# Transformer stack with indexed and differential attention, convolution and PEER expert layers

A Trainium2 kernel in raw Bass, and a series of changes to it. Each change is traced through the code, then its result is given.

One block holds five instruction streams. The sync engine streams 72 weight tiles through a two-slot ring, the tensor engine puts projections, scores and transposes into eight PSUM banks, and the scalar and vector engines evaluate activations, norms and softmaxes from those banks. In each PEER layer the pool engine gathers 128 expert rows per query, tile by tile, into the eight-slot `g_ring`; the vector engine takes dot products, the scalar engine builds `diag` matrices from the gated results, and the tensor engine sums the weighted rows. The differential attention runs 16 items, two row tiles by eight heads, as a software pipeline over trips `n`, followed by a per-row normalisation in `d_o` and `d_o2`. Large phase buffers share one `arena` tensor, and counted semaphores, with `link` and `settle` inside an engine, order the accesses.

## The inputs

The reference program's inputs, by name, type and shape:

~~~text
x: float32 [1, 256, 1024]
meta_tokens: float32 [16, 1024]
attn_norm: float32 [2, 1024]
mlp_norm: float32 [2, 1024]
mlp_w1: float32 [2, 1024, 4096]
mlp_w2: float32 [2, 4096, 1024]
a_w_in: float32 [1, 1024, 2120]
a_q_gain: float32 [1, 64]
a_k_gain: float32 [1, 64]
a_w_out: float32 [1, 1024, 1024]
kv_norm: float32 [1024]
kv_w: float32 [1024, 2064]
kv_f_bias: float32 [16]
kv_k_gain: float32 [64]
b_w_q: float32 [1, 1024, 1024]
b_q_gain: float32 [1, 64]
b_w_out: float32 [1, 1024, 1024]
c_2: float32 [1, 1024]
ada_w_2: float32 [2, 2, 1024, 3072]
ada_b_2: float32 [2, 2, 3072]
ln_g_2: float32 [2, 2, 1024]
ln_b_2: float32 [2, 2, 1024]
conv_w_in_2: float32 [1, 1024, 3072]
conv_w_2: float32 [1, 3, 1024]
conv_w_out_2: float32 [1, 1024, 1024]
attn_w_qkv_2: float32 [1, 1024, 3072]
attn_lambda_2: float32 [1, 4, 64]
attn_subln_g_2: float32 [1, 128]
attn_w_o_2: float32 [1, 1024, 1024]
peer_w_q_2: float32 [2, 1024, 2048]
peer_sub_keys_2: float32 [2, 2, 128, 128]
peer_u_2: float32 [2, 16384, 1024]
peer_v_2: float32 [2, 16384, 1024]
~~~

## The kernel

This version passes the check below. Parts that the changes do not touch are left out, as marked.

~~~python
import math
from contextlib import ExitStack
import numpy as np
import concourse.bass as bass
from concourse import mybir
F32 = mybir.dt.float32
U32 = mybir.dt.uint32
ALU = mybir.AluOpType
ACT = mybir.ActivationFunctionType
AX = mybir.AxisListType
P = 128
D = 1024
KC = D // P
SEQ = 256
N_META = 16
T = SEQ + N_META
FF = 4 * D
HD = 64
HEADS = 16
TILE_N = 512
CPT = TILE_N // P
EPS = 1e-6
LN_EPS = 1e-5
NEG = -1.0e30
GONE = -3.0e38
TOPK = 64
IDX_HEADS = 8
ALPHA = (2.0 * 2) ** 0.25
LAM_INIT = 0.8 - 0.6 * math.exp(-0.3)
A_HEADS = 8
PEER_HEADS = 8
PEER_KEYS = 128
PK = 16
N_EXPERTS = PEER_KEYS * PEER_KEYS
SLOTS = PEER_HEADS * PK
RING = 8
GRP = 4
ROWS = [(0, N_META), (N_META, P), (N_META + P, P)]
G_KI, G_QI, G_KV, G_Q = 0, 1, 2, 3
G_AOUT = 5
G_W1 = [7, 32]
G_W2 = [15, 40]
G_F, G_BK, G_BV, G_BQ, G_BOUT = 23, 24, 26, 28, 30
G_CONV, G_COUT = 48, 54
G_QKV, G_WO = 60, 66
G_PQ = [56, 68]
N_TILES = 72
VEC = {}
def _vec_layout():
    at = 0
    for name, n in (("attn_norm", 16), ("mlp_norm", 16), ("kv_norm", 8), ("ln_g", 32), ("ln_b", 32),
                    ("ada_b", 96), ("gain_q", 2), ("gain_k", 2), ("gain_bk", 1), ("gain_bq", 1),
                    ("conv_w", 24), ("c", 8), ("f_bias", 1), ("eps", 5)):
        VEC[name] = (at, n)
        at += n
    return at
N_VEC = _vec_layout()
TAB = {}
def _tab_layout():
    at = 0
    for name, n in (("ident", P), ("ones", T), ("ones_mean", P), ("block32", P), ("block64", P), ("cos", T),
                    ("sin", T), ("causal", T), ("iota16", PK), ("negsel", 16), ("zeros", P)):
        TAB[name] = (at, n)
        at += n
    return at
N_TAB = _tab_layout()
def build(nc, xT_in, w_stream, ada_w, tab_in, vec_in, alibi_in, subkeys, experts, lam_in, subln_in, out):
    ctx = ExitStack()
    with ctx:
        def sb(name, shape, dt=F32):
            return ctx.enter_context(nc.sbuf_tensor(name, shape, dt))
        def sem(name):
            return ctx.enter_context(nc.semaphore(name))
# ... lines 74 to 83 left out
        ARENA = 33 * 1024
        arena = sb("arena", [P, ARENA])
        banks = [ctx.enter_context(nc.psum_tensor(f"bank{i}", [P, TILE_N], F32)) for i in range(8)]
# ... lines 87 to 106 left out
        FIRST = first.at[0]
        sqT = first(KC, T)
        ATT = first.at[0]
# ... lines 110 to 147 left out
        RINGN = RING * 2 * D
        g_ring = arena[:, 0:RINGN].rearrange("p (r n) -> p r n", r=RING)
        peer = carve(RINGN)
        pqT = peer(16, SEQ)
        hrow = peer(2, D)
        sc = peer(16, PEER_KEYS)
        cand = peer(PEER_HEADS, PK * PK)
        eq = cand.rearrange("p h (i j) -> p h i j", i=PK)
        frow = peer(D)
        diag = peer(RING, P)
        sv = peer(16, PK)
        si = peer(16, PK, dt=U32)
        sif = peer(16, PK)
        ts_ = peer(PEER_HEADS, PK)
        pos = peer(PEER_HEADS, PK, dt=U32)
        posi = peer(PEER_HEADS, PK, dt=U32)
        posf = peer(PEER_HEADS, PK)
        e0 = peer(PEER_HEADS, PK)
        e1 = peer(PEER_HEADS, PK)
        gate = peer(2, SLOTS)
# ... lines 168 to 213 left out
        def table(name):
            at, n = TAB[name]
            return tab[:, at:at + n]
        def vcol(name, i=0, n=1):
            at, _ = VEC[name]
            return vec[:, at + i:at + i + n]
# ... lines 220 to 226 left out
        lin_done = sem("lin_done")
        sq_ready, ss_ready, rt_ready, hn_ready = sem("sq_ready"), sem("ss_ready"), sem("rt_ready"), sem("hn_ready")
        res_done = sem("res_done")
        dve_seq, act_seq, pool_seq = sem("dve_seq"), sem("act_seq"), sem("pool_seq")
        ki_roped, wi_ready, qi_roped, v_ready = sem("ki_roped"), sem("wi_ready"), sem("qi_roped"), sem("v_ready")
        pair_sq, pair_ss, pair_rt, pair_done = sem("pair_sq"), sem("pair_ss"), sem("pair_rt"), sem("pair_done")
        logit_done, logit_relu, logit_used = sem("logit_done"), sem("logit_relu"), sem("logit_used")
        mask_ready = sem("mask_ready")
        s_done, sm_done, nmx_done, exp_done = sem("s_done"), sem("sm_done"), sem("nmx_done"), sem("exp_done")
        pt_done, pt_copied, pv_done = sem("pt_done"), sem("pt_copied"), sem("pv_done")
        o_copied, ot_done, ot_copied = sem("o_copied"), sem("ot_done"), sem("ot_copied")
        relu_done, h1_done = sem("relu_done"), sem("h1_done")
        fz_done, fln_done, c_ready = sem("fz_done"), sem("fln_done"), sem("c_ready")
        ada_landed = [sem(f"ada_landed{s}") for s in range(4)]
        silu_done, ada_summed, ada_red, ada_ready = sem("silu_done"), sem("ada_summed"), sem("ada_red"), sem("ada_ready")
        mod_ready, xa_ready = sem("mod_ready"), sem("xa_ready")
        conv_copied, conv_z, conv_ready = sem("conv_copied"), sem("conv_z"), sem("conv_ready")
        xn_ready, mean_done, xc_done, sq2_done, var_done, rt2_done, ln_done = (
            sem("xn_ready"), sem("mean_done"), sem("xc_done"), sem("sq2_done"), sem("var_done"), sem("rt2_done"),
            sem("ln_done"))
        hrow_done, hrow_copied, pq_copied, sk_done, sc_copied, sc_used = (
            sem("hrow_done"), sem("hrow_copied"), sem("pq_copied"), sem("sk_done"), sem("sc_copied"), sem("sc_used"))
        ts_shift, ts_exp, idx_ready, idx_staged = sem("ts_shift"), sem("ts_exp"), sem("idx_ready"), sem("idx_staged")
        slot_open = sem("slot_open")
        g_landed = [sem(f"g_landed{r}") for r in range(RING)]
        slot_used = [sem(f"slot_used{r}") for r in range(RING)]
        dot_done, gelu_done, w_ready, diag_ready, f_done, f_copied, ft_done = (
            sem("dot_done"), sem("gelu_done"), sem("w_ready"), sem("diag_ready"), sem("f_done"),
            sem("f_copied"), sem("ft_done"))
        d_qk, d_v, d_s, d_smd, d_nm, d_exp, d_ad, d_ptd, d_ptc, d_pvd, d_oc, d_sqd, d_ssd, d_rtd, d_on = (
            sem("d_qk"), sem("d_v"), sem("d_s"), sem("d_smd"), sem("d_nm"), sem("d_exp"), sem("d_ad"), sem("d_ptd"),
            sem("d_ptc"), sem("d_pvd"), sem("d_oc"), sem("d_sqd"), sem("d_ssd"), sem("d_rtd"), sem("d_on"))
        lam_sum, lam_exp, lam_ready = sem("lam_sum"), sem("lam_exp"), sem("lam_ready")
        z_pad = sem("z_pad")
        out_done = sem("out_done")
        items_a = [(r, i) for r in range(3) for i in range(HEADS)]
        items_b = [(r, i) for r in (1, 2) for i in range(HEADS)]
        items_all = [(0, n, r, i) for n, (r, i) in enumerate(items_a)] + [(1, n, r, i) for n, (r, i) in enumerate(items_b)]
        items_d = [(r, h) for r in range(2) for h in range(A_HEADS)]
        def head_of(layer, i):
            return (i % 4) * 4 + i // 4 if layer == 0 else i
        block = ctx.enter_context(nc.Block())
        @block.sync
        def _(sp):
            sp.dma_start(xT[:, :, :], xT_in).then_inc(const_landed, 16)
            sp.dma_start(tab[:, :], tab_in).then_inc(const_landed, 16)
            sp.dma_start(vec[:, :], vec_in).then_inc(const_landed, 16)
            for s in range(2):
                sp.dma_start(wring[:, s], w_stream[s]).then_inc(w_landed[s], 16)
            sp.dma_start(alibi[:, :, :], alibi_in).then_inc(const_landed, 16)
            with sp.Fori(1, N_TILES // 2) as p:
                for s in range(2):
                    sp.wait_ge(lin_done, p * (2 * CPT) + (s - 1) * CPT)
                    sp.dma_start(wring[:, s], w_stream[2 * p + s]).then_inc(w_landed[s], 16)
            sp.wait_ge(ln_done, 4 * KC)
            sp.dma_start(out, x2).then_inc(out_done, 16)
            sp.wait_ge(out_done, 16)
        @block.gpsimd
        def _(pool):
            for s in range(4):
                pool.dma_start(ada_ring[:, s], ada_w[s]).then_inc(ada_landed[s], 16)
            pool.wait_ge(silu_done, 1)
            def ada_chunk(p, s, load):
                n = 4 * p + s
                pool.wait_ge(ada_landed[s], 16 * p + 16)
                nc.gpsimd.tensor_tensor(ada_prod, ada_ring[:, s], c_silu[:, :].unsqueeze(2).to_broadcast([P, KC, P]),
                                        ALU.mult).then_inc(pool_seq, 1)
                pool.wait_ge(pool_seq, 4 * n + 1)
                if load:
                    pool.dma_start(ada_ring[:, s], ada_w[4 * p + s + 4]).then_inc(ada_landed[s], 16)
                nc.gpsimd.tensor_tensor(ada_prod[:, 0:4], ada_prod[:, 0:4], ada_prod[:, 4:8],
                                        ALU.add).then_inc(pool_seq, 1)
                pool.wait_ge(pool_seq, 4 * n + 2)
                nc.gpsimd.tensor_tensor(ada_prod[:, 0:2], ada_prod[:, 0:2], ada_prod[:, 2:4],
                                        ALU.add).then_inc(pool_seq, 1)
                pool.wait_ge(pool_seq, 4 * n + 3)
                nc.gpsimd.tensor_tensor(ada_acc[:, bass.ds(n, 1)].rearrange("p a n -> p (a n)"), ada_prod[:, 0],
                                        ada_prod[:, 1], ALU.add).then_inc(pool_seq, 1)
                pool.wait_ge(pool_seq, 4 * n + 4)
            with pool.Fori(0, 23) as p:
                for s in range(4):
                    ada_chunk(p, s, True)
            for s in range(4):
                ada_chunk(23, s, False)
            pool.sem_inc(ada_summed, 1)
            for layer in range(2):
                for t in range(2):
                    pool.wait_ge(idx_ready, 2 * layer + t + 1)
                    if t == 0:
                        pool.wait_ge(xa_ready, 2 * layer + 2)
                    base = SLOTS * (2 * layer + t)
                    def gather8(k, b, wait_used):
                        n = base // RING + b
                        nc.gpsimd.tensor_copy(idx8[:, b], idx[:, t, bass.ds(k * (2 * RING) + b * RING, RING)]).then_inc(
                            idx_staged, 1)
                        rounds = k * 2 + n
                        pool.wait_ge(idx_staged, rounds + 1)
                        pool.sem_inc(slot_open, 1)
                        for r in range(RING):
                            if wait_used:
                                pool.wait_ge(slot_used[r], rounds)
                                pool.sem_inc(slot_open, 1)
                            pool.indirect_dma_start(
                                g_ring[:, r], None, experts[layer],
                                bass.IndirectOffsetOnAxis(idx8[:, b, r:r + 1], 0)).then_inc(g_landed[r], 16)
                    gather8(0, 0, base > 0)
                    gather8(0, 1, True)
                    with pool.Fori(1, SLOTS // RING // 2) as k:
                        gather8(k, 0, True)
                        gather8(k, 1, True)
        @block.tensor
        def _(pe):
            mm = nc.tensor.matmul
            def tile_landed(g):
                pe.wait_ge(w_landed[g % 2], 16 * (g // 2 + 1))
            def chunk(g, c, dst, rhs, inc=1):
                for kc in range(KC):
                    last = mm(dst, wring[:, g % 2, kc, c * P:(c + 1) * P], rhs(kc), start=kc == 0, stop=kc == KC - 1)
                last.then_inc(lin_done, inc)
            def rows(g, c0, n, dst, lhs, inc):
                for kc in range(KC):
                    last = mm(dst, lhs(kc), wring[:, g % 2, kc, c0:c0 + n], start=kc == 0, stop=kc == KC - 1)
                if inc:
                    last.then_inc(lin_done, inc)
            def norm_sums(i, n0):
                pe.wait_ge(sq_ready, i + 1)
                for kc in range(KC):
                    last = mm(banks[4][:, 0:T - n0], ones[:, 0:P], sqT[:, kc, n0:T], start=kc == 0, stop=kc == KC - 1)
                last.then_inc(ss_ready, 1)
            def attention(layer):
# ... lines 357 to 359 left out
                def scores(n):
# ... lines 361 to 363 left out
                    if n >= 4 or layer:
                        pe.wait_ge(sm_done, base + n - 3)
                    bank = banks[2 + n % 4][0:nq, 0:w]
                    if layer == 0:
                        j, g = i // 4, slice(32 * (i % 4), 32 * (i % 4) + 32)
                        mm(bank, qA[g, 2 * j, q0:w], kA[g, 0, 0:w], start=True, stop=False)
                        mm(bank, qA[g, 2 * j + 1, q0:w], kA[g, 1, 0:w], start=False, stop=True).then_inc(s_done, 1)
                    else:
                        g = slice(64 * (i % 2), 64 * (i % 2) + 64)
# ... lines 373 to 376 left out
                def turn(n):
                    r, i = items[n]
                    q0, nq = ROWS[r]
                    pe.wait_ge(exp_done, base + n + 1)
                    if n >= 2 or layer:
                        pe.wait_ge(pt_copied, base + n - 1)
                    for kt in range(r + 1):
                        k0, nk = ROWS[kt]
                        last = nc.tensor.transpose(banks[6 + n % 2][0:nk, kt * P:kt * P + nq],
                                                   att_p[0:nq, n % 4, k0:k0 + nk], ident[0:nq, 0:nq])
                    last.then_inc(pt_done, 1)
                def values(n):
                    r, i = items[n]
                    q0, nq = ROWS[r]
                    pe.wait_ge(pt_copied, base + n + 1)
                    if i == 0 and (r != items[0][0] or layer):
                        pe.wait_ge(o_copied, tiles0 + r - items[0][0])
# ... lines 394 to 400 left out
                N = len(items)
# ... lines 402 to 418 left out
            def out_proj(g0, n, rhs, done0):
                for g in (g0, g0 + 1):
                    tile_landed(g)
                    for c in range(CPT):
                        if g > g0:
                            pe.wait_ge(res_done, done0 + c + 1)
                        chunk(g, c, banks[c][:, 0:n], rhs)
# ... lines 426 to 485 left out
            def pair_sums(n):
                pe.wait_ge(pair_sq, n + 1)
                if n >= 2:
                    pe.wait_ge(pair_rt, n - 1)
                mm(banks[4 + n % 2][:, 0:T], table("block32"), sq_pair[:, n % 2, 0], start=True, stop=False)
                mm(banks[4 + n % 2][:, 0:T], table("block32"), sq_pair[:, n % 2, 1], start=False,
                   stop=True).then_inc(pair_ss, 1)
# ... lines 493 to 534 left out
            def chunk_sums(n):
                w = T if n < 8 else SEQ
                pe.wait_ge(pair_sq, 5 + n + 1)
                if n >= 2:
                    pe.wait_ge(pair_rt, 5 + n - 1)
                mm(banks[4 + n % 2][:, 0:w], table("block64"), sq_k[:, n % 2, 0:w], start=True,
                   stop=True).then_inc(pair_ss, 1)
# ... lines 542 to 565 left out
            pe.wait_ge(pair_done, 5 + 16)
            pe.wait_ge(c_ready, 1)
            attention(1)
            pe.wait_ge(ot_copied, 10)
# ... lines 570 to 576 left out
            def layer_norm(i):
                pe.wait_ge(xn_ready, (8, 24, 32, 48)[i])
                for kc in range(KC):
                    last = mm(banks[4][:, 0:SEQ], table("ones_mean"), xnT[:, kc], start=kc == 0, stop=kc == KC - 1)
                last.then_inc(mean_done, 1)
                pe.wait_ge(sq2_done, i + 1)
                for kc in range(KC):
                    last = mm(banks[5][:, 0:SEQ], table("ones_mean"), sq2T[:, kc], start=kc == 0, stop=kc == KC - 1)
                last.then_inc(var_done, 1)
            def peer_layer(layer):
# ... lines 587 to 614 left out
                for t in range(2):
                    base = SLOTS * (2 * layer + t)
                    acc = [banks[2 * t], banks[2 * t + 1]]
                    for b in range(2):
                        mm(acc[b][:, :], table("zeros"), hrow[:, t, b * TILE_N:(b + 1) * TILE_N], start=True, stop=False)
                    with pe.Fori(0, SLOTS // RING) as k:
                        for r in range(RING):
                            pe.wait_ge(diag_ready, k * RING + (base + r + 1))
                            for b in range(2):
                                last = mm(acc[b][:, :], diag[:, r], g_ring[:, r, D + b * TILE_N:D + (b + 1) * TILE_N],
                                          start=False, stop=False)
                            last.then_inc(slot_used[r], 1)
                    for b in range(2):
                        last = mm(acc[b][:, :], table("zeros"), hrow[:, t, b * TILE_N:(b + 1) * TILE_N], start=False,
                                  stop=True)
                    last.then_inc(f_done, 1)
                    for c in range(KC):
                        if c % 4 == 0:
                            pe.wait_ge(f_copied, 4 * layer + 2 * t + c // 4 + 1)
                            if t == 0 and c == 0:
                                pe.wait_ge(sc_copied, 8 * layer + 8)
                        last = nc.tensor.transpose(banks[4 + 2 * t + c // 4][:, (c % 4) * P:(c % 4 + 1) * P],
                                                   frow[:, c * P:(c + 1) * P], ident)
                        if c % 4 == 3:
                            last.then_inc(ft_done, 1)
            pe.wait_ge(mod_ready, 8)
            h2 = lambda kc: hT[:, kc, 0:SEQ]
# ... lines 642 to 704 left out
            N = len(items_d)
# ... lines 706 to 732 left out
        def _(act):
            af = nc.scalar.activation
            seq = [0]
            def link(ins):
                seq[0] += 1
                ins.then_inc(act_seq, 1)
                act.wait_ge(act_seq, seq[0])
            def norm_root(i, n0):
                if i:
                    act.wait_ge(res_done, 8 * i)
                af(sqT[:, :, n0:T], xT[:, :, n0:T], ACT.Square).then_inc(sq_ready, 1)
                act.wait_ge(ss_ready, i + 1)
                af(rt[:, 0, 0:T - n0], banks[4][:, 0:T - n0], ACT.Sqrt, scale=1.0 / D,
                   bias=vcol("eps", 0)).then_inc(rt_ready, 1)
# ... lines 747 to 770 left out
                def two(p, s, wait):
                    for c in range(CPT):
                        act.wait_ge(lin_done, p * (2 * CPT) + (CPT * (g0 + s) + c + 1))
                        if wait:
                            act.wait_ge(h1_done, p * (2 * CPT) + (32 * layer + CPT * (s - 1) + c + 1))
                        af(relu_buf[:, c, 0:n], banks[c][:, 0:n], ACT.Relu).then_inc(relu_done, 1)
# ... lines 777 to 786 left out
            def pair_squares(n, g, b):
                act.wait_ge(lin_done, CPT * g + b + 1)
                if n >= 2:
                    act.wait_ge(pair_ss, n - 1)
                link(af(sq_pair[:, n % 2, 0], banks[b][:, 0:T], ACT.Square))
                act.wait_ge(lin_done, CPT * g + b + 2)
                af(sq_pair[:, n % 2, 1], banks[b + 1][:, 0:T], ACT.Square).then_inc(pair_sq, 1)
            def pair_root(n, w, scale, eps):
                act.wait_ge(pair_ss, n + 1)
                if n >= 2:
                    act.wait_ge(pair_done, n - 1)
                af(rt[:, n % 2, 0:w], banks[4 + (n % 2 if n < 5 else (n - 5) % 2)][:, 0:w], ACT.Sqrt, scale=scale,
                   bias=vcol("eps", eps)).then_inc(pair_rt, 1)
# ... lines 800 to 822 left out
            link(af(fz[0:16, 1], banks[0][0:16, 0:T], ACT.Abs, bias=vcol("f_bias")[0:16]))
            af(fz[0:16, 0], banks[0][0:16, 0:T], ACT.Identity, bias=vcol("f_bias")[0:16]).then_inc(fz_done, 1)
            link(af(fz[0:16, 2], fz[0:16, 1], ACT.Exp, scale=-1.0))
            af(fz[0:16, 2], fz[0:16, 2], ACT.Ln, bias=ones[0:16, 0:1]).then_inc(fln_done, 1)
            def chunk_square(n, g, c, w):
                act.wait_ge(lin_done, CPT * g + c + 1)
                if n >= 2:
                    act.wait_ge(pair_ss, 5 + n - 1)
                af(sq_k[:, n % 2, 0:w], banks[c][:, 0:w], ACT.Square).then_inc(pair_sq, 1)
            def chunk_roots(g0, n0, w, scale, eps):
                for x in range(8):
                    chunk_square(n0 + x, g0 + x // CPT, x % CPT, w)
                    if x >= 1:
                        pair_root(5 + n0 + x - 1, w, scale, eps)
                pair_root(5 + n0 + 7, w, scale, eps)
# ... lines 838 to 847 left out
            def layer_norm(i):
                act.wait_ge(xc_done, i + 1)
                af(sq2T[:, :, :], xnT[:, :, :], ACT.Square).then_inc(sq2_done, 1)
                act.wait_ge(var_done, i + 1)
                af(rt[:, 0, 0:SEQ], banks[5][:, 0:SEQ], ACT.Sqrt, bias=vcol("eps", 2)).then_inc(rt2_done, 1)
            def peer_layer(layer):
                for t in range(2):
                    for b in range(2):
                        act.wait_ge(hrow_done, 4 * layer + 2 * t + b + 1)
                        nc.scalar.copy(hrow[:, t, b * TILE_N:(b + 1) * TILE_N], banks[4 + 2 * t + b][:, :]).then_inc(
                            hrow_copied, 1)
                for c in range(16):
                    act.wait_ge(lin_done, CPT * G_PQ[layer] + c + 1)
                    nc.scalar.copy(pqT[:, c], banks[c % CPT][:, 0:SEQ]).then_inc(pq_copied, 1)
                for t in range(2):
# ... lines 863 to 868 left out
                    if t == 0:
                        act.wait_ge(ts_shift, 2 * layer + t + 1)
                        af(ts_, ts_, ACT.Exp).then_inc(ts_exp, 1)
                act.wait_ge(ts_shift, 2 * layer + 2)
                af(ts_, ts_, ACT.Exp).then_inc(ts_exp, 1)
                for t in range(2):
                    base = SLOTS * (2 * layer + t)
                    def step(k, q, lag):
                        if q is not None:
                            act.wait_ge(dot_done, k * RING + (base + GRP * q + GRP))
                            af(gel8[:, GRP * q:GRP * q + GRP], act8[:, GRP * q:GRP * q + GRP], ACT.Gelu).then_inc(gelu_done, 1)
                        if lag is not None:
                            kk, qq, reuse = lag
                            act.wait_ge(w_ready, kk * (RING // GRP) + (base // GRP + qq + 1))
                            for r in range(GRP * qq, GRP * qq + GRP):
                                if reuse:
                                    act.wait_ge(slot_used[r], kk + base // RING)
                                nc.scalar.mul(diag[:, r], ident, w8[:, r:r + 1]).then_inc(diag_ready, 1)
                    first = base > 0
                    step(0, 0, None)
                    step(0, 1, (0, 0, first))
                    step(1, 0, (0, 1, first))
                    step(1, 1, (1, 0, True))
                    with act.Fori(2, SLOTS // RING) as k:
                        step(k, 0, (k - 1, 1, True))
                        step(k, 1, (k, 0, True))
                    step(None, None, (SLOTS // RING - 1, 1, True))
                    act.wait_ge(f_done, 2 * layer + t + 1)
                    if t:
                        act.wait_ge(ft_done, 4 * layer + 2)
                    for b in range(2):
                        nc.scalar.copy(frow[:, b * TILE_N:(b + 1) * TILE_N], banks[2 * t + b][:, :]).then_inc(f_copied, 1)
            for c in range(16):
                act.wait_ge(lin_done, CPT * G_CONV + c + 1)
# ... lines 903 to 911 left out
            act.wait_ge(lam_sum, 1)
            af(lexp, lsum, ACT.Exp).then_inc(lam_exp, 1)
            for c in range(16):
                act.wait_ge(lin_done, CPT * G_QKV + c + 1)
# ... lines 916 to 921 left out
            N = len(items_d)
            for n in range(N + 2):
# ... lines 924 to 933 left out
                if n >= 2:
                    x = n - 2
                    r, h = items_d[x]
                    w = (r + 1) * P
                    act.wait_ge(d_ptd, x + 1)
                    if x >= 2:
                        act.wait_ge(d_pvd, x - 1)
                    nc.scalar.copy(d_at[:, x % 2, 0:w], banks[6 + x % 2][:, 0:w]).then_inc(d_ptc, 1)
                    if h == A_HEADS - 1:
                        act.wait_ge(d_pvd, x + 1)
                        for b in range(2):
                            nc.scalar.copy(d_o[:, r, b * TILE_N:(b + 1) * TILE_N], banks[b][:, :]).then_inc(d_oc, 1)
            for r in range(2):
                act.wait_ge(d_oc, 2 * r + 2)
                af(d_o2[:, r], d_o[:, r], ACT.Square).then_inc(d_sqd, 1)
            for r in range(2):
                act.wait_ge(d_ssd, r + 1)
                af(d_rt[:, r], d_ss[:, r], ACT.Sqrt, scale=1.0 / P, bias=vcol("eps", 2)).then_inc(d_rtd, 1)
            for r in range(2):
                for b in range(2):
                    act.wait_ge(ot_done, 10 + 2 * r + b + 1)
                    src = banks[6 + b][:, :].rearrange("p (c q) -> p c q", c=4)
                    nc.scalar.copy(hT[:, 4 * b:4 * b + 4, r * P:(r + 1) * P], src).then_inc(ot_copied, 1)
            layer_norm(2)
            act.dma_start(skT, subkeys[1]).then_inc(sk_landed, 16)
            peer_layer(1)
            layer_norm(3)
        @block.vector
        def _(dve):
            v = nc.vector
            seq = [0]
            def link(ins):
                seq[0] += 1
                ins.then_inc(dve_seq, 1)
                dve.wait_ge(dve_seq, seq[0])
            def mark(ins):
                seq[0] += 1
                ins.then_inc(dve_seq, 1)
            def settle():
                dve.wait_ge(dve_seq, seq[0])
            def norm_scale(i, n0, outs):
                dve.wait_ge(rt_ready, i + 1)
                w = T - n0
                link(v.reciprocal(rinv[:, 0, 0:w], rt[:, 0, 0:w]))
                for dst, name, off in outs:
                    for c in range(KC):
                        v.scalar_tensor_tensor(dst[:, c, n0:T], xT[:, c, n0:T], vcol(name, off + c), rinv[:, 0, 0:w],
                                               ALU.mult, ALU.mult).then_inc(hn_ready, 1)
            def rope(a, b, out_a, out_b, done):
                cos, sin = table("cos"), table("sin")
                mark(v.tensor_tensor(rope_t[:, 0], a, cos, ALU.mult))
# ... lines 985 to 988 left out
                mark(v.tensor_tensor(out_a, rope_t[:, 0], rope_t[:, 1], ALU.subtract))
                v.tensor_tensor(out_b, rope_t[:, 2], rope_t[:, 3], ALU.add).then_inc(done, 1)
            def residual(g0, n0, last_of_tile):
                for x in range(2):
                    for c in range(CPT):
                        g = g0 + x * last_of_tile + last_of_tile - 1
                        dve.wait_ge(lin_done, CPT * g + c + 1)
                        k = CPT * x + c
                        v.tensor_tensor(xT[:, k, n0:T], banks[c][:, 0:T - n0], xT[:, k, n0:T], ALU.add).then_inc(res_done, 1)
            def attention(layer):
                items = items_a if layer == 0 else items_b
                base = 0 if layer == 0 else len(items_a)
                for n in range(len(items) + 3):
                    if n < len(items):
                        r, i = items[n]
                        q0, nq = ROWS[r]
                        w = q0 + nq
                        dve.wait_ge(s_done, base + n + 1)
                        if n >= 4:
                            dve.wait_ge(exp_done, base + n - 3)
                        bias = maskA[:, r - 1, 0:w] if layer == 0 and r else causal[0:nq, T - w if r else T - P:(T - P + N_META) if r == 0 else T]
                        v.tensor_tensor_reduce(att_sm[0:nq, n % 4, 0:w], banks[2 + n % 4][0:nq, 0:w], bias, 1.0, -3.0e38,
                                               ALU.add, ALU.max, att_mx[0:nq, r, i:i + 1]).then_inc(sm_done, 1)
                        dve.wait_ge(sm_done, base + n + 1)
                        v.tensor_scalar(att_nmx[0:nq, r, i:i + 1], att_mx[0:nq, r, i:i + 1],
                                        -(HD ** -0.5) if layer == 0 else -1.0, None, ALU.mult).then_inc(nmx_done, 1)
# ... lines 1015 to 1048 left out
                def two(p, s):
                    for c in range(CPT):
                        dve.wait_ge(relu_done, p * (2 * CPT) + (32 * layer + CPT * s + c + 1))
                        v.tensor_tensor(h1T[:, bass.ds(p * (2 * CPT) + (CPT * s + c), 1), 0:n].rearrange("p a n -> p (a n)"),
                                        relu_buf[:, c, 0:n], relu_buf[:, c, 0:n], ALU.mult).then_inc(h1_done, 1)
# ... lines 1054 to 1067 left out
            def pair_norm(n, b, gain, out_a, out_b):
                dve.wait_ge(pair_rt, n + 1)
                link(v.reciprocal(rinv[:, 1], rt[:, n % 2]))
                mark(v.scalar_tensor_tensor(pairn[:, 0], banks[b][:, 0:T], vcol(gain, 0), rinv[:, 1], ALU.mult, ALU.mult))
                link(v.scalar_tensor_tensor(pairn[:, 1], banks[b + 1][:, 0:T], vcol(gain, 1), rinv[:, 1], ALU.mult, ALU.mult))
                rope(pairn[:, 0], pairn[:, 1], out_a, out_b, pair_done)
                dve.wait_ge(pair_done, n + 1)
# ... lines 1075 to 1128 left out
            def modulate(i, xa):
                for c in range(KC):
                    v.tensor_scalar(hT[:, c, 0:SEQ], x2[:, c], adaM[:, i, 8 + c:9 + c], adaM[:, i, c:c + 1], ALU.mult,
                                    ALU.add).then_inc(mod_ready, 1)
            def layer_norm(i):
                dve.wait_ge(xn_ready, (8, 24, 32, 48)[i])
                dve.wait_ge(mean_done, i + 1)
                mean = banks[4][:, 0:SEQ].unsqueeze(1).to_broadcast([P, KC, SEQ])
                v.tensor_tensor(xnT, xnT, mean, ALU.subtract).then_inc(xc_done, 1)
                dve.wait_ge(rt2_done, i + 1)
                link(v.reciprocal(rinv[:, 0, 0:SEQ], rt[:, 0, 0:SEQ]))
                dve.wait_ge(xc_done, i + 1)
                for c in range(KC):
                    mark(v.scalar_tensor_tensor(xnT[:, c], xnT[:, c], vcol("ln_g", 8 * i + c), rinv[:, 0, 0:SEQ], ALU.mult,
                                                ALU.mult))
                settle()
                for c in range(KC):
                    v.tensor_scalar(x2[:, c], xnT[:, c], vcol("ln_b", 8 * i + c), None, ALU.add).then_inc(ln_done, 1)
                dve.wait_ge(ln_done, 8 * i + 8)
            def mixer_residual(i, g0, n_before):
                link(v.tensor_scalar(xaT, x2, ALPHA, None, ALU.mult))
                for k in range(KC):
                    dve.wait_ge(lin_done, CPT * g0 + k + 1)
                    v.scalar_tensor_tensor(xnT[:, k], banks[k % CPT][:, 0:SEQ], adaM[:, i, 16 + k:17 + k], xaT[:, k],
                                           ALU.mult, ALU.add).then_inc(xn_ready, 1)
            def top16(src, n, width, vals, inds):
                for c in range(n):
# ... lines 1156 to 1168 left out
            def peer_select(layer, t):
# ... lines 1170 to 1191 left out
                link(v.scalar_tensor_tensor(posf, e0, float(PEER_KEYS), e1, ALU.mult, ALU.add))
                v.tensor_copy(idx[:, t].rearrange("p (h k) -> p h k", h=PEER_HEADS), posf).then_inc(idx_ready, 1)
                link(v.tensor_copy(gsum, ts_[:, :, 0:1].rearrange("p h a -> p (h a)")))
                v.tensor_tensor(ts_, ts_, gsum.unsqueeze(2).to_broadcast([P, PEER_HEADS, PK]), ALU.subtract).then_inc(ts_shift, 1)
                dve.wait_ge(ts_exp, 2 * layer + t + 1)
                link(v.tensor_reduce(gsum, ts_, AX.X, ALU.add))
                link(v.reciprocal(ginv, gsum))
                v.tensor_tensor(gate[:, t].rearrange("p (h k) -> p h k", h=PEER_HEADS), ts_,
                                ginv.unsqueeze(2).to_broadcast([P, PEER_HEADS, PK]), ALU.mult).then_inc(sc_used, 1)
                dve.wait_ge(sc_used, 2 * layer + t + 1)
            def peer_layer(layer):
# ... lines 1203 to 1205 left out
                    peer_select(layer, t)
                dve.wait_ge(lin_done, CPT * (G_PQ[layer] + 4))
                dve.wait_ge(hrow_copied, 4 * layer + 4)
                v.tensor_scalar(xa2, x2, ALPHA, None, ALU.mult).then_inc(xa_ready, 2)
                for t in range(2):
                    base = SLOTS * (2 * layer + t)
                    def dots(k, q):
                        for r in range(GRP * q, GRP * q + GRP):
                            dve.wait_ge(g_landed[r], k * 16 + (16 * (base // RING) + 16))
                            v.tensor_tensor_reduce(g_ring[:, r, 0:D], g_ring[:, r, 0:D], hrow[:, t], 1.0, 0.0, ALU.mult, ALU.add,
                                                   act8[:, r:r + 1]).then_inc(dot_done, 1)
                    def gates(k, q):
                        dve.wait_ge(gelu_done, k * (RING // GRP) + (base // GRP + q + 1))
                        v.tensor_tensor(w8[:, GRP * q:GRP * q + GRP], gel8[:, GRP * q:GRP * q + GRP],
                                        gate[:, t, bass.ds(k * RING + GRP * q, GRP)], ALU.mult).then_inc(w_ready, 1)
                    dots(0, 0)
                    dots(0, 1)
                    gates(0, 0)
                    with dve.Fori(1, SLOTS // RING) as k:
                        dots(k, 0)
                        gates(k - 1, 1)
                        dots(k, 1)
                        gates(k, 0)
                    gates(SLOTS // RING - 1, 1)
                for r in range(RING):
                    dve.wait_ge(slot_used[r], SLOTS // RING * (2 * layer + 2))
                dve.wait_ge(xa_ready, 2 * layer + 2)
                n = 0
                for t in range(2):
                    for k in range(KC):
                        dve.wait_ge(ft_done, 4 * layer + 2 * t + k // 4 + 1)
                        v.scalar_tensor_tensor(xnT[:, k, t * P:(t + 1) * P],
                                               banks[4 + 2 * t + k // 4][:, (k % 4) * P:(k % 4 + 1) * P],
                                               adaM[:, i, 16 + k:17 + k], xa2[:, k, t * P:(t + 1) * P], ALU.mult,
                                               ALU.add).then_inc(xn_ready, 1)
            modulate(0, True)
            link(v.memset(zT[:, :, 0:2], 0.0))
# ... lines 1243 to 1263 left out
            link(v.tensor_tensor(lprod, lam4.rearrange("p (a b) d -> p a b d", b=2)[:, :, 0],
                                 lam4.rearrange("p (a b) d -> p a b d", b=2)[:, :, 1], ALU.mult))
            v.tensor_reduce(lsum, lprod, AX.X, ALU.add).then_inc(lam_sum, 1)
            link(v.tensor_scalar(sublns, subln, 1.0 - LAM_INIT, None, ALU.mult))
            dve.wait_ge(lam_exp, 1)
            link(v.tensor_tensor(lneg, lexp[:, 1:2], lexp[:, 0:1], ALU.subtract))
            link(v.tensor_scalar(lneg, lneg, -LAM_INIT, None, ALU.add))
            N = len(items_d)
            for n in range(N + 2):
                if n < N:
                    r, h = items_d[n]
                    w = (r + 1) * P
                    for p in range(2):
# ... lines 1277 to 1280 left out
                        v.tensor_tensor_reduce(d_sm[:, k % 4, 0:w], banks[2 + k % 4][:, 0:w], alibi[:, h, SEQ - w:SEQ],
                                               HD ** -0.5, -3.0e38, ALU.add, ALU.max, d_mx[:, k:k + 1]).then_inc(d_smd, 1)
                        dve.wait_ge(d_smd, k + 1)
                        v.tensor_scalar(d_nmx[:, k:k + 1], d_mx[:, k:k + 1], -1.0, None, ALU.mult).then_inc(d_nm, 1)
                if 1 <= n < N + 1:
                    x = n - 1
                    r, h = items_d[x]
                    w = (r + 1) * P
                    k = 2 * x
                    dve.wait_ge(d_exp, k + 2)
                    link(v.reciprocal(d_rs[:, k:k + 2], d_sum[:, k:k + 2]))
                    mark(v.tensor_scalar(d_a0[:, x % 2, 0:w], d_p[:, k % 4, 0:w], d_rs[:, k:k + 1], None, ALU.mult))
                    link(v.tensor_tensor(d_lr[:, k:k + 1], d_rs[:, k + 1:k + 2], lneg, ALU.mult))
                    if x >= 2:
                        dve.wait_ge(d_ptd, x - 1)
                    v.scalar_tensor_tensor(d_a[:, x % 2, 0:w], d_p[:, (k + 1) % 4, 0:w], d_lr[:, k:k + 1], d_a0[:, x % 2, 0:w],
                                           ALU.mult, ALU.add).then_inc(d_ad, 1)
            heads = lambda a: a.rearrange("p (h e) -> p h e", h=A_HEADS)
            for r in range(2):
                dve.wait_ge(d_sqd, r + 1)
                v.tensor_reduce(d_ss[:, r], heads(d_o2[:, r]), AX.X, ALU.add).then_inc(d_ssd, 1)
            for r in range(2):
                dve.wait_ge(d_rtd, r + 1)
                link(v.reciprocal(d_ri[:, r], d_rt[:, r]))
                link(v.tensor_tensor(heads(d_o[:, r]), heads(d_o[:, r]),
                                     d_ri[:, r].unsqueeze(2).to_broadcast([P, A_HEADS, P]), ALU.mult))
                v.tensor_tensor(heads(d_o2[:, r]), heads(d_o[:, r]),
                                sublns.unsqueeze(1).to_broadcast([P, A_HEADS, P]), ALU.mult).then_inc(d_on, 1)
            mixer_residual(2, G_WO, 0)
            layer_norm(2)
            peer_layer(1)
            layer_norm(3)
def _chunked(a):
    a = np.asarray(a).reshape(-1, KC, P)
    return a.transpose(2, 0, 1).reshape(P, -1)
def _tiles(w):
    k, n = w.shape
    w = w.reshape(k // D, KC, P, n // TILE_N, TILE_N)
    return w.transpose(3, 0, 2, 1, 4).reshape(-1, P, KC, TILE_N)
def _constants():
    tab = np.zeros((P, N_TAB), np.float32)
    def put(name, a):
        at, n = TAB[name]
        tab[:a.shape[0], at:at + n] = a
# ... lines 1325 to 1331 left out
    ang = np.arange(T, dtype=np.float32)[None, :] * inv.astype(np.float32)[part % 32][:, None]
    put("cos", np.cos(ang))
    put("sin", np.sin(ang))
    key, q = np.arange(T)[None, :], part[:, None] + N_META + P
    put("causal", np.where(key <= q, 0.0, NEG).astype(np.float32))
    put("iota16", np.tile(np.arange(PK, dtype=np.float32), (P, 1)))
    put("negsel", -np.eye(16, dtype=np.float32))
    dist = (part[:, None] + P - np.arange(SEQ)[None, :]).astype(np.float32)
    slopes = 2.0 ** (-(8.0 / A_HEADS) * np.arange(1, A_HEADS + 1, dtype=np.float32))
    alibi = np.stack([np.where(dist >= 0, -s * dist * np.float32(HD ** 0.5), NEG) for s in slopes], 1).astype(np.float32)
    return tab, alibi
def kernel(**inputs):
    import concourse.bacc as bacc
    from concourse.bass_utils import run_bass_kernel_spmd
    i = {k: np.asarray(a) for k, a in inputs.items()}
    f32 = np.float32
    a_in = i["a_w_in"][0]
    wq, wk, wv, wqi, wki, wwi = np.split(a_in, [1024, 1280, 1536, 2048, 2112], axis=1)
    def halves(w, heads):
        w = w.reshape(D, -1, 2, HD // 2)[:, heads]
        return [w[:, :, s].reshape(D, -1) for s in (0, 1)]
    def pad(*parts):
        w = np.concatenate(parts, axis=1)
        return np.concatenate([w, np.zeros((D, TILE_N - w.shape[1]), f32)], axis=1) if w.shape[1] < TILE_N else w
# ... lines 1356 to 1371 left out
    def put(name, a):
        at, n = VEC[name]
        vec[:a.shape[0], at:at + n] = a
# ... lines 1375 to 1379 left out
    for name, src in (("gain_q", "a_q_gain"), ("gain_k", "a_k_gain")):
        put(name, np.tile(i[src][0].reshape(2, 32).T, (4, 1)))
    put("gain_bk", np.tile(i["kv_k_gain"], 2)[:, None])
    put("gain_bq", np.tile(i["b_q_gain"][0], 2)[:, None])
# ... lines 1384 to 1389 left out
    arrays = {
# ... lines 1391 to 1399 left out
        "lam_in": np.tile(i["attn_lambda_2"][0][None], (P, 1, 1)),
        "subln_in": np.tile(i["attn_subln_g_2"][0][None], (P, 1)),
# ... lines 1402 to 1404 left out
    d = {k: nc.dram_tensor(k, a.shape, F32, kind="ExternalInput").ap() for k, a in arrays.items()}
    out = nc.dram_tensor("outT", (P, KC, SEQ), F32, kind="ExternalOutput").ap()
# ... lines 1407 to 1411 left out
~~~

## The check

Each version is built for the chip and then run in the instruction-level simulator with its race detector on. The run must end, and the outputs must be finite and agree with the reference within bounds. A version can fail by a data race (a PSUM bank conflict among them), a semaphore race, a deadlock, NaN or inf, wrong values, a read of memory that it has not written, or a refusal by the build. The simulator fills memory that was never written with NaN and refuses most reads of bytes that still belong to an earlier tile.

## Change 1, to the kernel above

~~~diff
--- before.py
+++ after.py
@@ -247,11 +247,9 @@
         hrow_done, hrow_copied, pq_copied, sk_done, sc_copied, sc_used = (
             sem("hrow_done"), sem("hrow_copied"), sem("pq_copied"), sem("sk_done"), sem("sc_copied"), sem("sc_used"))
         ts_shift, ts_exp, idx_ready, idx_staged = sem("ts_shift"), sem("ts_exp"), sem("idx_ready"), sem("idx_staged")
-        slot_open = sem("slot_open")
         g_landed = [sem(f"g_landed{r}") for r in range(RING)]
-        slot_used = [sem(f"slot_used{r}") for r in range(RING)]
-        dot_done, gelu_done, w_ready, diag_ready, f_done, f_copied, ft_done = (
-            sem("dot_done"), sem("gelu_done"), sem("w_ready"), sem("diag_ready"), sem("f_done"),
+        dot_done, gelu_done, w_ready, diag_ready, slot_used, f_done, f_copied, ft_done = (
+            sem("dot_done"), sem("gelu_done"), sem("w_ready"), sem("diag_ready"), sem("slot_used"), sem("f_done"),
             sem("f_copied"), sem("ft_done"))
         d_qk, d_v, d_s, d_smd, d_nm, d_exp, d_ad, d_ptd, d_ptc, d_pvd, d_oc, d_sqd, d_ssd, d_rtd, d_on = (
             sem("d_qk"), sem("d_v"), sem("d_s"), sem("d_smd"), sem("d_nm"), sem("d_exp"), sem("d_ad"), sem("d_ptd"),
@@ -319,13 +317,10 @@
                         n = base // RING + b
                         nc.gpsimd.tensor_copy(idx8[:, b], idx[:, t, bass.ds(k * (2 * RING) + b * RING, RING)]).then_inc(
                             idx_staged, 1)
-                        rounds = k * 2 + n
-                        pool.wait_ge(idx_staged, rounds + 1)
-                        pool.sem_inc(slot_open, 1)
+                        pool.wait_ge(idx_staged, k * 2 + (n + 1))
                         for r in range(RING):
                             if wait_used:
-                                pool.wait_ge(slot_used[r], rounds)
-                                pool.sem_inc(slot_open, 1)
+                                pool.wait_ge(slot_used, k * (2 * RING) + (n * RING + r + 1 - RING))
                             pool.indirect_dma_start(
                                 g_ring[:, r], None, experts[layer],
                                 bass.IndirectOffsetOnAxis(idx8[:, b, r:r + 1], 0)).then_inc(g_landed[r], 16)
@@ -623,7 +618,7 @@
                             for b in range(2):
                                 last = mm(acc[b][:, :], diag[:, r], g_ring[:, r, D + b * TILE_N:D + (b + 1) * TILE_N],
                                           start=False, stop=False)
-                            last.then_inc(slot_used[r], 1)
+                            last.then_inc(slot_used, 1)
                     for b in range(2):
                         last = mm(acc[b][:, :], table("zeros"), hrow[:, t, b * TILE_N:(b + 1) * TILE_N], start=False,
                                   stop=True)
@@ -882,7 +877,7 @@
                             act.wait_ge(w_ready, kk * (RING // GRP) + (base // GRP + qq + 1))
                             for r in range(GRP * qq, GRP * qq + GRP):
                                 if reuse:
-                                    act.wait_ge(slot_used[r], kk + base // RING)
+                                    act.wait_ge(slot_used, kk * RING + (base + r + 1 - RING))
                                 nc.scalar.mul(diag[:, r], ident, w8[:, r:r + 1]).then_inc(diag_ready, 1)
                     first = base > 0
                     step(0, 0, None)
@@ -943,12 +938,10 @@
                         act.wait_ge(d_pvd, x + 1)
                         for b in range(2):
                             nc.scalar.copy(d_o[:, r, b * TILE_N:(b + 1) * TILE_N], banks[b][:, :]).then_inc(d_oc, 1)
-            for r in range(2):
-                act.wait_ge(d_oc, 2 * r + 2)
-                af(d_o2[:, r], d_o[:, r], ACT.Square).then_inc(d_sqd, 1)
-            for r in range(2):
-                act.wait_ge(d_ssd, r + 1)
-                af(d_rt[:, r], d_ss[:, r], ACT.Sqrt, scale=1.0 / P, bias=vcol("eps", 2)).then_inc(d_rtd, 1)
+                        act.wait_ge(d_oc, 2 * r + 2)
+                        af(d_o2[:, r], d_o[:, r], ACT.Square).then_inc(d_sqd, 1)
+                        act.wait_ge(d_ssd, r + 1)
+                        af(d_rt[:, r], d_ss[:, r], ACT.Sqrt, scale=1.0 / P, bias=vcol("eps", 2)).then_inc(d_rtd, 1)
             for r in range(2):
                 for b in range(2):
                     act.wait_ge(ot_done, 10 + 2 * r + b + 1)
@@ -1227,8 +1220,7 @@
                         dots(k, 1)
                         gates(k, 0)
                     gates(SLOTS // RING - 1, 1)
-                for r in range(RING):
-                    dve.wait_ge(slot_used[r], SLOTS // RING * (2 * layer + 2))
+                dve.wait_ge(slot_used, SLOTS * (2 * layer + 2))
                 dve.wait_ge(xa_ready, 2 * layer + 2)
                 n = 0
                 for t in range(2):
@@ -1295,16 +1287,14 @@
                         dve.wait_ge(d_ptd, x - 1)
                     v.scalar_tensor_tensor(d_a[:, x % 2, 0:w], d_p[:, (k + 1) % 4, 0:w], d_lr[:, k:k + 1], d_a0[:, x % 2, 0:w],
                                            ALU.mult, ALU.add).then_inc(d_ad, 1)
-            heads = lambda a: a.rearrange("p (h e) -> p h e", h=A_HEADS)
             for r in range(2):
                 dve.wait_ge(d_sqd, r + 1)
-                v.tensor_reduce(d_ss[:, r], heads(d_o2[:, r]), AX.X, ALU.add).then_inc(d_ssd, 1)
-            for r in range(2):
+                v.tensor_reduce(d_ss[:, r], d_o2[:, r].rearrange("p (h e) -> p h e", h=A_HEADS), AX.X, ALU.add).then_inc(d_ssd, 1)
                 dve.wait_ge(d_rtd, r + 1)
                 link(v.reciprocal(d_ri[:, r], d_rt[:, r]))
-                link(v.tensor_tensor(heads(d_o[:, r]), heads(d_o[:, r]),
-                                     d_ri[:, r].unsqueeze(2).to_broadcast([P, A_HEADS, P]), ALU.mult))
-                v.tensor_tensor(heads(d_o2[:, r]), heads(d_o[:, r]),
+                o = d_o[:, r].rearrange("p (h e) -> p h e", h=A_HEADS)
+                link(v.tensor_tensor(o, o, d_ri[:, r].unsqueeze(2).to_broadcast([P, A_HEADS, P]), ALU.mult))
+                v.tensor_tensor(d_o2[:, r].rearrange("p (h e) -> p h e", h=A_HEADS), o,
                                 sublns.unsqueeze(1).to_broadcast([P, A_HEADS, P]), ALU.mult).then_inc(d_on, 1)
             mixer_residual(2, G_WO, 0)
             layer_norm(2)
@@ -1338,6 +1328,7 @@
     put("negsel", -np.eye(16, dtype=np.float32))
     dist = (part[:, None] + P - np.arange(SEQ)[None, :]).astype(np.float32)
     slopes = 2.0 ** (-(8.0 / A_HEADS) * np.arange(1, A_HEADS + 1, dtype=np.float32))
+    alibi = np.where(dist >= 0, -dist[:, None] * slopes[None, :, None].transpose(0, 1, 2) * HD ** 0.5 if False else 0, 0)
     alibi = np.stack([np.where(dist >= 0, -s * dist * np.float32(HD ** 0.5), NEG) for s in slopes], 1).astype(np.float32)
     return tab, alibi
 def kernel(**inputs):
~~~

This change replaces the per-slot `slot_used` semaphores with one counter, drops `slot_open`, adds an overwritten `alibi` assignment, and moves the `d_o2` square and `d_rt` root into the scalar item loop, with the vector tail done row by row. Two things are to be checked: whether every `d_ssd` wait can be met where it now stands, and whether each `slot_used` threshold implies its slot was consumed.

The moved lines stand under `if h == A_HEADS - 1:`, so `act.wait_ge(d_ssd, r + 1)` is first met at item 7, trip `n` = 9, with threshold 1. `d_ssd` is posted by `v.tensor_reduce(d_ss[:, r], ...)`, which follows the vector engine's loop over all 16 items. That loop must pass `dve.wait_ge(d_exp, k + 2)` with `k = 2 * x`, up to 32. The scalar loop also has `N + 2` trips and from `n` = 2 on ends each with item `x = n - 2`; the exponentials are among the lines left out before that, and a lag of two over `N + 2` trips puts item `n`'s two in trip `n`. Stopped in trip 9, the scalar engine has posted 2 × 10 = 20. The vector engine stops at x = 10, which needs 22. The missing two belong to scalar trip 10, behind the `d_ssd` wait, and `d_ssd` lies behind the vector loop. The circle is closed.

The tensor engine posts `slot_used` once per slot, and the Trainium skill ("TensorE: Matmul & The Clock Gate") has matmuls complete in program order. Thresholds ending in `r + 1 - RING` therefore name slot `r`'s preceding use, and `SLOTS * (2 * layer + 2)` covers both tiles. The counter is sound, yet the run never ends.

Verdict: it deadlocks.

Result: the version deadlocked.

~~~text
DeadlockException: Deadlock detected!
simulate(): machine quiescent with 9 timeline(s) still parked — deadlock:
  Core 0: DVE waits for ACT, ACT waits for DVE.
  The program has branches, so an instruction said to be still to come may never run.
  Core 0: DVE is stuck at I-8770 (Reciprocal, kernel.py:1283): d_exp (Sem192) is 20 and must be >= 22. ACT I-6207 (Activation, kernel.py:927) would add 1, but comes 3 instructions after I-6204, where ACT is stuck; 11 more instructions would add to it.
  Core 0: ACT is stuck at I-6204 (Activation, kernel.py:944): d_ssd (Sem199) is 0 and must be >= 1. DVE I-8858 (TensorReduce, kernel.py:1292) would add 1, but comes 62 instructions after I-8770, where DVE is stuck; 1 more instruction would add to it.
[cut]
~~~

## Change 2, to the kernel above

~~~diff
--- before.py
+++ after.py
@@ -155,6 +155,7 @@
         eq = cand.rearrange("p h (i j) -> p h i j", i=PK)
         frow = peer(D)
         diag = peer(RING, P)
+        junk = peer(D)
         sv = peer(16, PK)
         si = peer(16, PK, dt=U32)
         sif = peer(16, PK)
@@ -247,11 +248,9 @@
         hrow_done, hrow_copied, pq_copied, sk_done, sc_copied, sc_used = (
             sem("hrow_done"), sem("hrow_copied"), sem("pq_copied"), sem("sk_done"), sem("sc_copied"), sem("sc_used"))
         ts_shift, ts_exp, idx_ready, idx_staged = sem("ts_shift"), sem("ts_exp"), sem("idx_ready"), sem("idx_staged")
-        slot_open = sem("slot_open")
         g_landed = [sem(f"g_landed{r}") for r in range(RING)]
-        slot_used = [sem(f"slot_used{r}") for r in range(RING)]
-        dot_done, gelu_done, w_ready, diag_ready, f_done, f_copied, ft_done = (
-            sem("dot_done"), sem("gelu_done"), sem("w_ready"), sem("diag_ready"), sem("f_done"),
+        dot_done, gelu_done, w_ready, diag_ready, slot_used, f_done, f_copied, ft_done = (
+            sem("dot_done"), sem("gelu_done"), sem("w_ready"), sem("diag_ready"), sem("slot_used"), sem("f_done"),
             sem("f_copied"), sem("ft_done"))
         d_qk, d_v, d_s, d_smd, d_nm, d_exp, d_ad, d_ptd, d_ptc, d_pvd, d_oc, d_sqd, d_ssd, d_rtd, d_on = (
             sem("d_qk"), sem("d_v"), sem("d_s"), sem("d_smd"), sem("d_nm"), sem("d_exp"), sem("d_ad"), sem("d_ptd"),
@@ -319,13 +318,10 @@
                         n = base // RING + b
                         nc.gpsimd.tensor_copy(idx8[:, b], idx[:, t, bass.ds(k * (2 * RING) + b * RING, RING)]).then_inc(
                             idx_staged, 1)
-                        rounds = k * 2 + n
-                        pool.wait_ge(idx_staged, rounds + 1)
-                        pool.sem_inc(slot_open, 1)
+                        pool.wait_ge(idx_staged, k * 2 + (n + 1))
                         for r in range(RING):
                             if wait_used:
-                                pool.wait_ge(slot_used[r], rounds)
-                                pool.sem_inc(slot_open, 1)
+                                pool.wait_ge(slot_used, k * (2 * RING) + (n * RING + r + 1 - RING))
                             pool.indirect_dma_start(
                                 g_ring[:, r], None, experts[layer],
                                 bass.IndirectOffsetOnAxis(idx8[:, b, r:r + 1], 0)).then_inc(g_landed[r], 16)
@@ -623,7 +619,7 @@
                             for b in range(2):
                                 last = mm(acc[b][:, :], diag[:, r], g_ring[:, r, D + b * TILE_N:D + (b + 1) * TILE_N],
                                           start=False, stop=False)
-                            last.then_inc(slot_used[r], 1)
+                            last.then_inc(slot_used, 1)
                     for b in range(2):
                         last = mm(acc[b][:, :], table("zeros"), hrow[:, t, b * TILE_N:(b + 1) * TILE_N], start=False,
                                   stop=True)
@@ -882,7 +878,7 @@
                             act.wait_ge(w_ready, kk * (RING // GRP) + (base // GRP + qq + 1))
                             for r in range(GRP * qq, GRP * qq + GRP):
                                 if reuse:
-                                    act.wait_ge(slot_used[r], kk + base // RING)
+                                    act.wait_ge(slot_used, kk * RING + (base + r + 1 - RING))
                                 nc.scalar.mul(diag[:, r], ident, w8[:, r:r + 1]).then_inc(diag_ready, 1)
                     first = base > 0
                     step(0, 0, None)
@@ -1227,8 +1223,7 @@
                         dots(k, 1)
                         gates(k, 0)
                     gates(SLOTS // RING - 1, 1)
-                for r in range(RING):
-                    dve.wait_ge(slot_used[r], SLOTS // RING * (2 * layer + 2))
+                dve.wait_ge(slot_used, SLOTS * (2 * layer + 2))
                 dve.wait_ge(xa_ready, 2 * layer + 2)
                 n = 0
                 for t in range(2):
@@ -1338,6 +1333,7 @@
     put("negsel", -np.eye(16, dtype=np.float32))
     dist = (part[:, None] + P - np.arange(SEQ)[None, :]).astype(np.float32)
     slopes = 2.0 ** (-(8.0 / A_HEADS) * np.arange(1, A_HEADS + 1, dtype=np.float32))
+    alibi = np.where(dist >= 0, -dist[:, None] * slopes[None, :, None].transpose(0, 1, 2) * HD ** 0.5 if False else 0, 0)
     alibi = np.stack([np.where(dist >= 0, -s * dist * np.float32(HD ** 0.5), NEG) for s in slopes], 1).astype(np.float32)
     return tab, alibi
 def kernel(**inputs):
~~~

This change merges the per-slot `slot_used` semaphores into one counter, removes `slot_open`, carves an unused `junk` buffer from the arena, and adds an `alibi` assignment that the next line overwrites. Two things are to be checked: whether each `slot_used` threshold implies that the `g_ring` and `diag` slot about to be rewritten was consumed, and whether the `peer` carvings, shifted by `junk`, stay inside `arena`.

`last.then_inc(slot_used, 1)` fires once per slot, at position `base` + 8k + r. The Trainium skill ("TensorE: Matmul & The Clock Gate") states that matmuls complete in program order, so a count of m means the first m slots are consumed, by the vector engine's dots too, since each `diag` is built behind `dot_done`, `gelu_done` and `w_ready`. With `n = base // RING + b`, the pool's threshold equals `base` + 8(2k + b) + r + 1 − 8, the count of slot r's preceding use; for base 0, k 0, b 1, r 3 it is 4. The scalar threshold `kk * RING + (base + r + 1 - RING)` protects `diag[:, r]` the same way, and the vector engine's 256 and 512 cover both tiles of each layer. `idx8[:, b]` is restaged only after the intervening group waited for all eight slots that used it.

`peer` starts at `RINGN` = 16,384. `pqT` to `diag` take 12,288 columns, so `junk` occupies 28,672 to 29,696, and `sv` to `gate` take 1,792 more, ending at 31,488. That leaves 2,304 of 33,792 columns for carvings among the lines left out; `idx` and `skT` (256 each), `idx8` (16), `act8`, `gel8`, `w8`, `gsum` and `ginv` (8 each), sized by their uses, would bring the end to 32,056. The added `alibi` expression selects 0 and is replaced by the next line.

Verdict: it passes the check.

Result: the version passed the check.

## Change 3, to the kernel above

~~~diff
--- before.py
+++ after.py
@@ -1295,16 +1295,14 @@
                         dve.wait_ge(d_ptd, x - 1)
                     v.scalar_tensor_tensor(d_a[:, x % 2, 0:w], d_p[:, (k + 1) % 4, 0:w], d_lr[:, k:k + 1], d_a0[:, x % 2, 0:w],
                                            ALU.mult, ALU.add).then_inc(d_ad, 1)
-            heads = lambda a: a.rearrange("p (h e) -> p h e", h=A_HEADS)
             for r in range(2):
                 dve.wait_ge(d_sqd, r + 1)
-                v.tensor_reduce(d_ss[:, r], heads(d_o2[:, r]), AX.X, ALU.add).then_inc(d_ssd, 1)
-            for r in range(2):
+                v.tensor_reduce(d_ss[:, r], d_o2[:, r].rearrange("p (h e) -> p h e", h=A_HEADS), AX.X, ALU.add).then_inc(d_ssd, 1)
                 dve.wait_ge(d_rtd, r + 1)
                 link(v.reciprocal(d_ri[:, r], d_rt[:, r]))
-                link(v.tensor_tensor(heads(d_o[:, r]), heads(d_o[:, r]),
-                                     d_ri[:, r].unsqueeze(2).to_broadcast([P, A_HEADS, P]), ALU.mult))
-                v.tensor_tensor(heads(d_o2[:, r]), heads(d_o[:, r]),
+                o = d_o[:, r].rearrange("p (h e) -> p h e", h=A_HEADS)
+                link(v.tensor_tensor(o, o, d_ri[:, r].unsqueeze(2).to_broadcast([P, A_HEADS, P]), ALU.mult))
+                v.tensor_tensor(d_o2[:, r].rearrange("p (h e) -> p h e", h=A_HEADS), o,
                                 sublns.unsqueeze(1).to_broadcast([P, A_HEADS, P]), ALU.mult).then_inc(d_on, 1)
             mixer_residual(2, G_WO, 0)
             layer_norm(2)
~~~

This change merges the vector engine's two final loops over rows into one, so that each row is reduced, normalised and scaled before the next, while the scalar engine's loops stay as they were. Two things are to be checked: whether the `d_sqd`, `d_ssd` and `d_rtd` waits of the two engines can all be met in their new order, and whether `d_o2[:, r]` is overwritten only after its reduction.

The scalar engine squares both rows first: it waits for `d_oc` at 2 and 4, counts its own item loop has posted, two copies per row, and raises `d_sqd` to 2. Its second loop needs `d_ssd` 1, then 2. The vector engine passes `d_sqd` 1, reduces row 0 and posts `d_ssd` 1. The scalar root of row 0 then posts `d_rtd` 1, which releases the vector engine's reciprocal, product and scale. In trip 1, `d_sqd` 2 is already there, the reduction posts `d_ssd` 2, the second root posts `d_rtd` 2, and the vector engine finishes. Each wait is fed by an instruction ahead of the other engine's next wait, so no circle forms.

Row r of `d_o2` is read by `v.tensor_reduce(d_ss[:, r], ...)`. Its completion posts `d_ssd`, the root waits for that, and the scale that rewrites `d_o2[:, r]` stands behind `dve.wait_ge(d_rtd, r + 1)`. The in-place product on `d_o[:, r]` follows `d_sqd` r + 1, so the square has read it. While row 0 is processed, the square of row 1 touches only row 1.

Verdict: it passes the check.

Result: the version passed the check.

## Change 4, on top of change 2

~~~diff
--- before.py
+++ after.py
@@ -155,7 +155,6 @@
         eq = cand.rearrange("p h (i j) -> p h i j", i=PK)
         frow = peer(D)
         diag = peer(RING, P)
-        junk = peer(D)
         sv = peer(16, PK)
         si = peer(16, PK, dt=U32)
         sif = peer(16, PK)
@@ -1290,16 +1289,14 @@
                         dve.wait_ge(d_ptd, x - 1)
                     v.scalar_tensor_tensor(d_a[:, x % 2, 0:w], d_p[:, (k + 1) % 4, 0:w], d_lr[:, k:k + 1], d_a0[:, x % 2, 0:w],
                                            ALU.mult, ALU.add).then_inc(d_ad, 1)
-            heads = lambda a: a.rearrange("p (h e) -> p h e", h=A_HEADS)
             for r in range(2):
                 dve.wait_ge(d_sqd, r + 1)
-                v.tensor_reduce(d_ss[:, r], heads(d_o2[:, r]), AX.X, ALU.add).then_inc(d_ssd, 1)
-            for r in range(2):
+                v.tensor_reduce(d_ss[:, r], d_o2[:, r].rearrange("p (h e) -> p h e", h=A_HEADS), AX.X, ALU.add).then_inc(d_ssd, 1)
                 dve.wait_ge(d_rtd, r + 1)
                 link(v.reciprocal(d_ri[:, r], d_rt[:, r]))
-                link(v.tensor_tensor(heads(d_o[:, r]), heads(d_o[:, r]),
-                                     d_ri[:, r].unsqueeze(2).to_broadcast([P, A_HEADS, P]), ALU.mult))
-                v.tensor_tensor(heads(d_o2[:, r]), heads(d_o[:, r]),
+                o = d_o[:, r].rearrange("p (h e) -> p h e", h=A_HEADS)
+                link(v.tensor_tensor(o, o, d_ri[:, r].unsqueeze(2).to_broadcast([P, A_HEADS, P]), ALU.mult))
+                v.tensor_tensor(d_o2[:, r].rearrange("p (h e) -> p h e", h=A_HEADS), o,
                                 sublns.unsqueeze(1).to_broadcast([P, A_HEADS, P]), ALU.mult).then_inc(d_on, 1)
             mixer_residual(2, G_WO, 0)
             layer_norm(2)
~~~

This change removes the `junk` carving and merges the vector engine's two final row loops into one that reduces, normalises and scales each row in turn. Two things are to be checked: whether the row-by-row `d_rtd` waits can be met by a scalar engine that squares both rows before taking any root, and whether the `peer` buffers carved after `junk` remain disjoint and in bounds at their new offsets.

The vector engine's first trip waits for `d_sqd` 1, posts `d_ssd` 1, then stands at `dve.wait_ge(d_rtd, r + 1)` for 1. The scalar engine meanwhile needs only `d_oc` 2 and 4, posted by its own four copies, to raise `d_sqd` to 2. It then meets `d_ssd` 1, which the vector engine posted before stopping, and its first root posts `d_rtd` 1. It next waits for `d_ssd` 2; the vector engine, released, scales row 0, finds `d_sqd` at 2 and posts that count, and the second root posts `d_rtd` 2. The rewriting of `d_o2[:, r]` lies behind `d_rtd`, itself behind the reduction's `d_ssd`, so the squares are read first.

From 16,384, `pqT`, `hrow`, `sc`, `cand`, `frow` and `diag` take 4,096 + 3 × 2,048 + 2 × 1,024 columns, so `diag` ends at 28,672 and `sv` begins there. `sv`, `si`, `sif` and `gate` take 256 columns each and the six buffers from `ts_` to `e1` 128 each, side by side up to 30,464 of 33,792. The dot products' elementwise output goes to `g_ring[:, r, 0:D]`, below 16,384, so these ranges are untouched by it.

Verdict: it passes the check.

Result: the version passed the check.

## Change 5, on top of change 4

~~~diff
--- before.py
+++ after.py
@@ -155,6 +155,7 @@
         eq = cand.rearrange("p h (i j) -> p h i j", i=PK)
         frow = peer(D)
         diag = peer(RING, P)
+        junk = peer(D)
         sv = peer(16, PK)
         si = peer(16, PK, dt=U32)
         sif = peer(16, PK)
@@ -313,22 +314,19 @@
                     if t == 0:
                         pool.wait_ge(xa_ready, 2 * layer + 2)
                     base = SLOTS * (2 * layer + t)
-                    def gather8(k, b, wait_used):
-                        n = base // RING + b
-                        nc.gpsimd.tensor_copy(idx8[:, b], idx[:, t, bass.ds(k * (2 * RING) + b * RING, RING)]).then_inc(
-                            idx_staged, 1)
-                        pool.wait_ge(idx_staged, k * 2 + (n + 1))
+                    def gather8(k, wait_used):
+                        done = base // RING
+                        nc.gpsimd.tensor_copy(idx8[:, 0], idx[:, t, bass.ds(k * RING, RING)]).then_inc(idx_staged, 1)
+                        pool.wait_ge(idx_staged, k + (done + 1))
                         for r in range(RING):
                             if wait_used:
-                                pool.wait_ge(slot_used, k * (2 * RING) + (n * RING + r + 1 - RING))
+                                pool.wait_ge(slot_used, k * RING + (base + r + 1 - RING))
                             pool.indirect_dma_start(
                                 g_ring[:, r], None, experts[layer],
-                                bass.IndirectOffsetOnAxis(idx8[:, b, r:r + 1], 0)).then_inc(g_landed[r], 16)
-                    gather8(0, 0, base > 0)
-                    gather8(0, 1, True)
-                    with pool.Fori(1, SLOTS // RING // 2) as k:
-                        gather8(k, 0, True)
-                        gather8(k, 1, True)
+                                bass.IndirectOffsetOnAxis(idx8[:, 0, r:r + 1], 0)).then_inc(g_landed[r], 16)
+                    gather8(0, base > 0)
+                    with pool.Fori(1, SLOTS // RING) as k:
+                        gather8(k, True)
         @block.tensor
         def _(pe):
             mm = nc.tensor.matmul
@@ -938,12 +936,10 @@
                         act.wait_ge(d_pvd, x + 1)
                         for b in range(2):
                             nc.scalar.copy(d_o[:, r, b * TILE_N:(b + 1) * TILE_N], banks[b][:, :]).then_inc(d_oc, 1)
-            for r in range(2):
-                act.wait_ge(d_oc, 2 * r + 2)
-                af(d_o2[:, r], d_o[:, r], ACT.Square).then_inc(d_sqd, 1)
-            for r in range(2):
-                act.wait_ge(d_ssd, r + 1)
-                af(d_rt[:, r], d_ss[:, r], ACT.Sqrt, scale=1.0 / P, bias=vcol("eps", 2)).then_inc(d_rtd, 1)
+                        act.wait_ge(d_oc, 2 * r + 2)
+                        af(d_o2[:, r], d_o[:, r], ACT.Square).then_inc(d_sqd, 1)
+                        act.wait_ge(d_ssd, r + 1)
+                        af(d_rt[:, r], d_ss[:, r], ACT.Sqrt, scale=1.0 / P, bias=vcol("eps", 2)).then_inc(d_rtd, 1)
             for r in range(2):
                 for b in range(2):
                     act.wait_ge(ot_done, 10 + 2 * r + b + 1)
@@ -1207,7 +1203,7 @@
                     def dots(k, q):
                         for r in range(GRP * q, GRP * q + GRP):
                             dve.wait_ge(g_landed[r], k * 16 + (16 * (base // RING) + 16))
-                            v.tensor_tensor_reduce(g_ring[:, r, 0:D], g_ring[:, r, 0:D], hrow[:, t], 1.0, 0.0, ALU.mult, ALU.add,
+                            v.tensor_tensor_reduce(junk, g_ring[:, r, 0:D], hrow[:, t], 1.0, 0.0, ALU.mult, ALU.add,
                                                    act8[:, r:r + 1]).then_inc(dot_done, 1)
                     def gates(k, q):
                         dve.wait_ge(gelu_done, k * (RING // GRP) + (base // GRP + q + 1))
~~~

This change stages gather indices in `idx8[:, 0]` alone, sends the dot products' elementwise output to a restored `junk`, and moves the `d_o2` square and `d_rt` root into the scalar item loop. Two things are to be checked: whether `idx8[:, 0]` is rewritten only after the earlier gathers have read it, and whether the vector engine can post `d_ssd` while the scalar engine waits inside its loop.

In layer 0, `t` = 0, `base` is 0, so `gather8(0, base > 0)` copies eight indices into `idx8[:, 0]`, waits for `idx_staged` 1 and issues eight gathers with no `slot_used` wait. Each gather reads `idx8[:, 0, r:r + 1]` and adds 16 to `g_landed[r]` when it completes. The first trip of `pool.Fori(1, SLOTS // RING)` opens with another `nc.gpsimd.tensor_copy(idx8[:, 0], ...)`; its `slot_used` waits come after that copy. The Trainium skill ("DMA: Bandwidth & Descriptors") gives the completion semaphore as the ordering available, and the copy has waited for none of `g_landed`. It overwrites index words that the first gather may still be reading: a data race.

The second place is faulty too. `act.wait_ge(d_ssd, r + 1)` at item 7 precedes the later exponentials that the vector engine's 16-item loop needs before it can reduce. That loop follows `G_QKV = 60`, after this PEER layer at tile 56, so it is met later. Successive dots also rewrite `junk` with only `g_landed` waits between them, but they need slots 0 and 1 landed, whereas the staging copy needs only the gathers' issue.

Verdict: it fails with a data race.

Result: the version failed with a data race.

~~~text
RaceCondition: Single-core race (core 0)
WRITE(arena) without proper synchronization with prior op READ(arena) that updates g_landed0 to 16, but this WRITE only waited on g_landed0 >= 0.
Prior Instruction I-285 :  PL DMACopy out=[dt.float32@arena_set:[[33792, 128], [1, 2048]]] in=[dt.float32@experts0_set:[[2048, 16384], [1, 2048]], dt.uint32@arena_set+31760:[[33792, 128], [1, 1]], R[Pool_last_index_283]] queue=qPoolDynamic mode=Copy oob_is_err=True cce_op=AluOpType.bypass single_packet=False ant_dge_precooked=False  update:S[g_landed0]+=16
Current Instruction I-312 :  PL TensorCopy out=[dt.uint32@arena_set+31760:[[33792, 128], [1, 8]]] in=[dt.uint32@arena_set:R[Pool_tmp_319][[33792, 128], [1, 8]]]  update:S[idx_staged]++1
~~~
